# A change to a kernel

A Trainium2 kernel in raw Bass. Each change is traced through the code before it is run; then its result is given, and at the end why.

## The inputs

From the reference program:

~~~python
D_MODEL = 1024
BATCH = 1
SEQ = 512
DEPTH = 2
N_EVEN = (DEPTH + 1) // 2
N_ODD = DEPTH // 2
QBLK = 128
EPS = 1e-6
MASK_VALUE = -1e30
A_WIDTH = D_MODEL // 2
A_HEAD_DIM = 64
A_HEADS = A_WIDTH // (2 * A_HEAD_DIM)
B_WIDTH = D_MODEL - A_WIDTH
POOL_WINDOWS = (2, 4, 8, 16)
B_GROUPS = len(POOL_WINDOWS)
B_GROUP_DIM = B_WIDTH // B_GROUPS
AB_IN = 3 * A_WIDTH + B_WIDTH
C_HEAD_DIM = 64
C_Q_HEADS = D_MODEL // C_HEAD_DIM
C_KV_HEADS = 2
C_GROUP = C_Q_HEADS // C_KV_HEADS
C_WINDOW = 128
C_IN = (C_Q_HEADS + 2 * C_KV_HEADS) * C_HEAD_DIM
D_FF = 2816
CONV_W = 3
DEPTH_2 = 1
HEAD_DIM = 64
SSD_HEADS = 16
SSD_GROUPS = 2
SSD_STATE = 128
SSD_CONV = 4
SSD_CHUNK = 128
SSD_WIDTH = SSD_HEADS * HEAD_DIM
SSD_BC_WIDTH = SSD_GROUPS * SSD_STATE
SSD_XBC_WIDTH = SSD_WIDTH + 2 * SSD_BC_WIDTH
FOX_HEADS = 16
FOX_WIDTH = FOX_HEADS * HEAD_DIM
Q_BLOCK = 128
MIX_WIDTH = SSD_WIDTH + FOX_WIDTH
FFN_CONV = 3
NORM_EPS = 1e-6
Z_END = SSD_WIDTH
XBC_END = Z_END + SSD_XBC_WIDTH
def setup_inputs(seed=0):
    out = dict(first_inputs(seed))
    for name, value in second_inputs(seed + 1).items():
        if name != "x":
            out[name + "_2"] = value
    return out
def setup_inputs(seed=0):
    import zlib
    import numpy as np
    out = dict(_drawn_inputs(seed))
    spreads = {}
    factors = {'a_q_norm': 4.448,
     'a_k_norm': 5.637,
     'a_sub_norm': 4.216,
     'c_norm': 7.07,
     'c_q_norm': 8.0,
     'c_k_norm': 8.0,
     'f_norm': 2.944,
     'f_conv_b': 2.929,
     'norm_mix_w_2': 4.262,
     'ssd_conv_b_2': 21.406,
     'ssd_norm_w_2': 35.686,
     'fox_q_norm_w_2': 32.381,
     'fox_k_norm_w_2': 27.299,
     'norm_ffn_w_2': 17.483,
     'ffn_conv_b_2': 18.109,
     'c_sinks': 8.0,
     'ssd_d_2': 64.0}
    for name, (base, spread) in spreads.items():
        noise = np.random.default_rng([zlib.crc32(name.encode()), seed]).standard_normal(out[name].shape)
        drawn = base * np.exp(spread * noise) if base else spread * noise
        out[name] = jnp.asarray(drawn.astype(out[name].dtype))
    for name, factor in factors.items():
        out[name] = (out[name] * factor).astype(out[name].dtype)
    return out
~~~

## The kernel

This version passes the check below. Parts that the changes do not touch are left out, as marked.

~~~python
from contextlib import ExitStack
import concourse.bass as bass
from concourse import mybir
F32 = mybir.dt.float32
F32R = mybir.dt.float32r
BF16 = mybir.dt.bfloat16
ALU = mybir.AluOpType
ACT = mybir.ActivationFunctionType
P = 128
T = 512
D = 1024
DC = D // P
# ... lines 13 to 47 left out
PHASES = [
# ... lines 49 to 54 left out
    ("F2_U0", 12, 8, 2), ("F2_D0", 8, 12, 1), ("F2_U1", 10, 8, 2), ("F2_D1", 8, 10, 1),
# ... lines 56 to 106 left out
def slab_columns(a, i):
    s = a + 2 * i if isinstance(i, int) else a
# ... lines 109 to 119 left out
def blocks_program(nc, weights, xt, params, consts, scratch, out):
    with ExitStack() as ctx:
        def sem(name):
            return ctx.enter_context(nc.semaphore(name))
        place = [-(-nc.sbuf_base // 32) * 32]
        def at(name, cols, dt=F32, offset=None):
            off = place[0] if offset is None else offset
            t = nc.alloc_sbuf_tensor_at(name, [P, cols], dt, offset=off)
            if offset is None:
                place[0] += -(-cols * 4 // 32) * 32
            return t
        x = at("x", DC * T)
        xn_hi, xn_lo = at("xn_hi", DC * T, F32R), at("xn_lo", DC * T, F32R)
        mix_at = place[0]
        mix_hi, mix_lo = at("mix_hi", DC * T, F32R), at("mix_lo", DC * T, F32R)
# ... lines 135 to 161 left out
        psum = ctx.enter_context(nc.psum_tensor("banks", [P, 8, T], F32))
        def chunk(t, c, lo=0, hi=T):
            return t[:, bass.ds(c * T + lo, hi - lo)]
# ... lines 165 to 176 left out
        sq_q, sq_k, sq_o = chunk(tn, 0), chunk(tn, 1), chunk(tn, 2)
        sq_high, sq_rest = [chunk(more_r, 1), chunk(more_r, 2)], [chunk(tn_r, 0), chunk(tn_r, 1)]
        A_SPLIT, C_SPLIT, X_SPLIT = (4, 5), (3, 5, 6, 8), tuple(range(4, 16))
        sub_rs = chunk(more, 0)
        neg_max, row_sum, row_inv = small[:, 0:8], small[:, 8:16], small[:, 16:24]
        lam_s, lam_e, neg_lam, sub_g = small[:, 24:26], small[:, 26:28], small[:, 28:29], small[:, 29:30]
        qg = small[:, 30:33]
        neg_sink = small[:, 34:50]
        consts_in, masks_in = sem("consts_in"), sem("masks_in")
        gains_in, params_in, late_params_in = sem("gains_in"), sem("params_in"), sem("late_params_in")
        raw_first, hi_first, lo_first = [sem(f"raw_first{q}") for q in range(4)], sem("hi_first"), sem("lo_first")
        h_scaled = sem("h_scaled")
        x_in = [sem(f"x_in{q}") for q in range(5)]
        sq_second, hi_half = sem("sq_second"), sem("hi_half")
        raw_in = [sem("raw_in0"), sem("raw_in1")]
        hi_done, lo_done = sem("hi_done"), sem("lo_done")
        mm_done = sem("mm_done")
        banks_read = sem("banks_read")
        x_added, sq_done, sq_summed = sem("x_added"), sem("sq_done"), sem("sq_summed")
        stat_done, rs_ready = sem("stat_done"), sem("rs_ready")
        t_hi, xn_ready = sem("t_hi"), sem("xn_ready")
        conv_init, conv_done = sem("conv_init"), sem("conv_done")
        silu_done, prod_done, hid_hi_done, hid_lo_done = sem("silu_done"), sem("prod_done"), sem("hid_hi_done"), sem("hid_lo_done")
        act_self, dve_self = sem("act_self"), sem("dve_self")
        setup_done, lam_sum, lam_exp = sem("setup_done"), sem("lam_sum"), sem("lam_exp")
        pair_ready = sem("pair_ready")
        d_high, d_rest, c_high, c_rest = sem("d_high"), sem("d_rest"), sem("c_high"), sem("c_rest")
        f_high, f_rest = sem("f_high"), sem("f_rest")
        d_sq, d_stat, d_rs, d_qk = sem("d_sq"), sem("d_stat"), sem("d_rs"), sem("d_qk")
        d_turned_v, d_v = sem("d_turned_v"), sem("d_v")
        d_scored, d_max, d_exp, d_fin = sem("d_scored"), sem("d_max"), sem("d_exp"), sem("d_fin")
        d_pt, d_copied, d_pv, d_out = sem("d_pt"), sem("d_copied"), sem("d_pv"), sem("d_out")
        pooled_done, pool_mm, pool_high, pool_low = sem("pooled_done"), sem("pool_mm"), sem("pool_high"), sem("pool_low")
        sub_sq, sub_stat, sub_done, sub_scaled = sem("sub_sq"), sem("sub_stat"), sem("sub_done"), sem("sub_scaled")
        sub_high, sub_low, sub_last = sem("sub_high"), sem("sub_low"), sem("sub_last")
        cum_in = [sem("cum_in0"), sem("cum_in1")]
        x_scaled_in = sem("x_scaled_in")
        x_init, x_taps, x_silu, z_silu = sem("x_init"), sem("x_taps"), sem("x_silu"), sem("z_silu")
        dtf_ready, dtf_exp, cs_ready, cs_stored = sem("dtf_ready"), sem("dtf_exp"), sem("cs_ready"), sem("cs_stored")
        a_exp = sem("a_exp")
        turned, taken = sem("turned"), sem("taken")
        decays = sem("decays")
        cb_done, cb_taken = sem("cb_done"), sem("cb_taken")
        xd_ready, st_done, st_taken = sem("xd_ready"), sem("st_done"), sem("st_taken")
        acs_in = [sem("acs_in0"), sem("acs_in1")]
        grow_ready, seg_ready, decay_ready, score_ready, c_ready = sem("grow_ready"), sem("seg_ready"), sem("decay_ready"), sem("score_ready"), sem("c_ready")
        y_done, y_taken, gated = sem("y_done"), sem("y_taken"), sem("gated")
        g_sq, g_sum, g_stat = sem("g_sq"), sem("g_sum"), sem("g_stat")
        stored = sem("stored")
        unit_done, unit_read = sem("unit_done"), sem("unit_read")
        g_rs, g_scaled, g_hi = sem("g_rs"), sem("g_scaled"), sem("g_hi")
        mix_first, mix_second = sem("mix_first"), sem("mix_second")
        x_spilled = [sem("x_spilled0"), sem("x_spilled1")]
        f_in = [sem("f_in0"), sem("f_in1")]
        f_cum = [sem("f_cum0"), sem("f_cum1")]
        f_sq, f_stat, f_rs, f_qk = sem("f_sq"), sem("f_stat"), sem("f_rs"), sem("f_qk")
        f_turned_v, f_v = sem("f_turned_v"), sem("f_v")
        f_scored, f_max, f_exp, f_fin = sem("f_scored"), sem("f_max"), sem("f_exp"), sem("f_fin")
        f_pt, f_copied, f_pv, f_hi, f_out = sem("f_pt"), sem("f_copied"), sem("f_pv"), sem("f_hi"), sem("f_out")
        c_sq, c_stat, c_rs, c_qk = sem("c_sq"), sem("c_stat"), sem("c_rs"), sem("c_qk")
        c_turned_v, c_v = sem("c_turned_v"), sem("c_v")
        c_scored, c_max, c_exp, c_fin = sem("c_scored"), sem("c_max"), sem("c_exp"), sem("c_fin")
        c_pt, c_copied, c_pv, c_hi, c_out = sem("c_pt"), sem("c_copied"), sem("c_pv"), sem("c_hi"), sem("c_out")
        class Self:
            def __init__(self, eng, s):
                self.eng, self.s, self.n = eng, s, 0
            def mark(self, ins):
                ins.then_inc(self.s, 1)
                self.n = self.n + 1
            def wait(self):
                self.eng.wait_ge(self.s, self.n)
            def loop(self, n, body, per, head=0, tail=0):
                at = []
                def counted(i):
                    if not (isinstance(i, int) and i < head):
                        if not at:
                            at.append(self.n)
                        self.n = at[0] - head * per + i * per
                    body(i)
                    if isinstance(i, int) and head <= i < n - tail:
                        assert self.n == at[0] + (i + 1 - head) * per, (self.n, per)
                pairs(self.eng, n, counted, head, tail)
                if not tail:
                    self.n = at[0] + (n - head) * per
        run_sum, soft = chunk(att, 0), chunk(att, 1)
        raw_v, u_exp = chunk(att, 2), chunk(att, 3)
        ln_v, one_u, diff_u = chunk(att, 12), chunk(att, 13), chunk(att, 14)
        xdt = att[:, 4 * T:12 * T].rearrange("p (j f) -> p j f", j=4)
        b_tok = big[:, 20 * T:22 * T].rearrange("p (j f) -> p j f", j=4)
        cb = [chunk(big, 22), chunk(big, 23)]
        state = [chunk(att, 12 + j) for j in range(3)]
        xd = chunk(att, 15)
        acs = [chunk(att, 0), chunk(att, 1)]
        seg = [chunk(att, 2), chunk(att, 3), chunk(tn, 2), chunk(more, 0)]
        grow = [rs, rsk]
        c_grow = [chunk(tn, 0), chunk(tn, 1), chunk(more, 1), chunk(more, 2)]
# ... lines 273 to 367 left out
        def _(sp):
            for q, (k0, k1) in enumerate(FIRST_PIECES):
                cols = slice(k0 * T, k1 * T)
                sp.dma_start(x[:, cols], xt[:, cols]).then_inc(x_in[q], 16)
                part = slice(k0 * 2 * P, k1 * 2 * P)
                sp.dma_start(raw[:, part], weights[0:P, part]).then_inc(raw_first[q] if q < 4 else raw_in[0], 16)
            def late_loads():
                sp.dma_start(con[:, MASKS_AT:NCON], consts[:, MASKS_AT:NCON]).then_inc(masks_in, 16)
                sp.dma_start(par[:, LATE_AT:NPAR], params[:, LATE_AT:NPAR]).then_inc(late_params_in, 16)
            def slab(a, i, cols):
                if not (isinstance(i, int) and a + 2 * i < 2):
                    sp.wait_ge(lo_done, a + 2 * i - 1)
                sp.dma_start(raw[:, (a % 2) * SLAB:(a % 2) * SLAB + cols],
                             weights[bass.ds((a + 2 * i) * P, P), 0:cols]).then_inc(raw_in[a % 2], 16)
            def stream(name, lo=0, hi=None):
# ... lines 383 to 388 left out
                if n:
                    pairs(sp, n, body)
# ... lines 391 to 395 left out
            for step in order:
                if step == "A":
                    slab(1, 0, slab_columns(1, 0))
                    sp.dma_start(con[:, 0:MASKS_AT], consts[:, 0:MASKS_AT]).then_inc(consts_in, 16)
                    sp.dma_start(par[:, GAINS_AT:LATE_AT], params[:, GAINS_AT:LATE_AT]).then_inc(params_in, 16)
# ... lines 401 to 407 left out
                elif step == "S":
# ... lines 409 to 413 left out
                    def decay_row(h):
                        if h < 2:
                            sp.wait_ge(turned, 1)
                        else:
                            sp.wait_ge(seg_ready, 4 * (h - 1))
                            sp.wait_ge(grow_ready, h - 1)
                        sp.dma_start(acs[h % 2], scratch[h:h + 1, :].to_broadcast([P, T])).then_inc(acs_in[h % 2], 16)
                    def spill(s, m):
                        v = 2 * (s - xi) + m
                        sp.wait_ge(unit_read, unit_of(s, m) + 1)
                        sp.dma_start(spilled(v), stage[v % 2]).then_inc(x_spilled[v % 2], 16)
                    def fetch(it, whiches=(0, 1, 2)):
                        for w in whiches:
                            v = 6 * (it // 2) + 2 * w + it % 2
                            sp.wait_ge(x_spilled[v % 2], 16 * (v // 2 + 1))
                            sp.dma_start(f_qkv[it % 2][w], spilled(v)).then_inc(f_in[it % 2], 16)
                    def cums(it):
                        for m in range(2):
                            if it == 0 and m == 0:
                                sp.wait_ge(g_stat, 1)
                            elif it == 0:
                                sp.wait_ge(score_ready, SSD_HEADS)
                            elif it == 1 and m == 0:
                                sp.wait_ge(mix_second, 4)
                            elif it == 1:
                                sp.wait_ge(g_scaled, 4)
                            else:
                                sp.wait_ge(f_max, 8 * (it - 1))
                            sp.dma_start(f_bias[it % 2][m], scratch[32 + 2 * it + m:33 + 2 * it + m, :].to_broadcast([P, T])).then_inc(f_cum[it % 2], 16)
                    for s in (z, z + 1):
                        load(s)
                    sp.wait_ge(cs_ready, 1)
                    sp.dma_start(scratch[0:48, :], run_sum[0:48, :]).then_inc(cs_stored, 16)
                    load(z + 2)
                    sp.wait_ge(cs_stored, 16)
                    decay_row(0)
                    decay_row(1)
                    for t in range(S_STEPS):
                        h, part = head_step(t)
                        q, r = pair_step(t)
                        if S_PREP - 2 <= t < S_PREP:
                            decay_row(t - S_PREP + 4)
                        if r in (1, 2) and 2 * q + 3 + r < SSD_HEADS:
                            decay_row(2 * q + 3 + r)
                        if t >= 2:
                            for s in S_FILL[1][t - 2]:
                                load(s + 3)
                        if t >= 1:
                            for s, m in S_FILL[2][t - 1]:
                                if s >= xi:
                                    spill(s, m)
                        if (h, part) == (12, 1):
                            sp.wait_ge(cb_done, 2)
                            sp.wait_ge(st_done, 6)
                            fetch(0)
                        if (h, part) == (14, 1):
                            sp.wait_ge(c_ready, SSD_HEADS)
                            fetch(1, (0, 1))
                        if t == S_PREP + 2 * SSD_HEADS:
                            cums(0)
                    for s in S_FILL[1][S_STEPS - 2] + S_FILL[1][S_STEPS - 1]:
                        load(s + 3)
                    sp.wait_ge(g_scaled, 8)
                    fetch(1, (2,))
                    for s, m in S_FILL[2][S_STEPS - 1]:
                        spill(s, m)
                    cums(1)
                    for g in range(X_STEPS + 2):
                        it = g // 3
                        if g % 3 == 0 and it < X_PAIRS - 2:
                            sp.wait_ge(f_qk, 2 * it + 2)
                            sp.wait_ge(f_turned_v, it + 1)
                            fetch(it + 2)
                        if g % 3 == 0 and 1 <= it < X_PAIRS - 1:
                            cums(it + 1)
                        if g >= 2:
                            for s in X_FILL[1][g - 2]:
                                if s + 3 < xo + 4:
                                    load(s + 3)
# ... lines 493 to 501 stand in the diff
        def _(pool):
            def sum_squares(base):
                for c in range(1, DC if base else DC // 2):
                    n = base // DC * (DC - 1) + c
                    pool.wait_ge(sq_done, base + c + 1)
                    if n > 1:
                        pool.wait_ge(sq_summed, n - 1)
                    pool.tensor_tensor(chunk(sq, 0), chunk(sq, 0), chunk(sq, c), ALU.add).then_inc(sq_summed, 1)
            sum_squares(0)
            for step in order:
                if step == "A":
                    for n in range(2 * A_HEADS):
                        it, which = n // 2, n % 2
                        if it < 2:
                            pool.wait_ge(banks_read, which + 1)
                        else:
                            pool.wait_ge(unit_read, 2 * which + it - 1)
                        if n >= 2:
                            pool.wait_ge(d_stat, n - 1)
                        q = chunk(big, 4 * which + it)
                        pool.tensor_tensor((sq_q, sq_k)[which], q, q, ALU.mult).then_inc(d_sq, 1)
                        if n in A_SPLIT:
                            pool.wait_ge(d_sq, n + 1)
                            pool.wait_ge(d_high, A_SPLIT.index(n) + 1)
                            pool.tensor_tensor(sq_rest[which], (sq_q, sq_k)[which], sq_high[which].bitcast(F32), ALU.subtract).then_inc(d_rest, 1)
                    for h in range(A_HEADS - 1):
                        pool.wait_ge(d_out, h + 1)
                        if h:
                            pool.wait_ge(sub_stat, h)
                        pool.tensor_tensor(sq_o, chunk(big, h), chunk(big, h), ALU.mult).then_inc(sub_sq, 1)
                        pool.wait_ge(sub_high, h + 1)
                        pool.tensor_tensor(a_sub_lo(h), chunk(big, h), a_sub_hi(h).bitcast(F32), ALU.subtract).then_inc(sub_low, 1)
                    sum_squares(8)
                elif step == "C":
                    for n in range(1 + C_PAIRS):
                        c = 8 if n == 0 else n - 1
                        pool.wait_ge(unit_read, UNITS_BEFORE[FIRST["C_Q0"]] + c + 1 if n else UNITS_BEFORE[FIRST["C_KV"]] + 1)
                        if n == 0:
                            pool.wait_ge(xn_ready, 24)
                        if n >= 2:
                            pool.wait_ge(c_stat, n - 1)
                        pool.tensor_tensor((sq_q, sq_k)[n % 2], chunk(big, c), chunk(big, c), ALU.mult).then_inc(c_sq, 1)
                    sum_squares(24)
                elif step == "S":
                    def group_sum(c):
                        n = c - 1 - c // 4
# ... lines 548 to 551 left out
                        pool.tensor_tensor(first, first, chunk(big, 12 + c), ALU.add).then_inc(g_sum, 1)
# ... lines 553 to 587 left out
        def _(pe):
            def slab(a, i, k_n, m_n, hi, lo, waits=None, between=None):
                p = a % 2
                s = a + 2 * i
                if not (isinstance(s, int) and s == 0):
                    pe.wait_ge(lo_done, s + 1)
                if not isinstance(s, int):
# ... lines 595 to 625 left out
            def linear(name, hi, lo, waits, stats=None):
                a, n, (k, m) = FIRST[name], NSLAB[name], KM[name]
                def body(i):
                    slab(a, i, k, m, hi, lo, waits if isinstance(i, int) and i == 0 else None)
                    first = stats is not None and isinstance(i, int) and i == 0
# ... lines 631 to 637 left out
            def down(name, hb):
# ... lines 639 to 645 left out
                def body(i):
                    if not (isinstance(i, int) and i == 0):
# ... lines 648 to 667 left out
            def stat(base):
                if base == 0:
                    pe.wait_ge(consts_in, 16)
                pe.wait_ge(sq_summed, (base // DC + 1) * (DC - 1))
# ... lines 672 to 1040 left out
            def c_stage():
                def first_slab(s):
# ... lines 1043 to 1048 left out
                    for k in range(DC):
# ... lines 1050 to 1056 left out
                        for m in range(2):
                            last = product(k, m, w_hi, xl, stop=(k == DC - 1))
                            if k == DC - 1:
# ... lines 1060 to 1161 left out
        def _(act):
            me = Self(act, act_self)
            made = set()
            def hi(a, i):
                s = a + 2 * i
                if isinstance(s, int) and (s >= last_slab or s in made):
# ... lines 1168 to 1170 left out
                if not isinstance(s, int):
# ... lines 1172 to 1174 left out
                sl = slice(p * SLAB, p * SLAB + slab_columns(a, i))
# ... lines 1176 to 1180 left out
            def add(name, x_base=None, gain=None):
# ... lines 1182 to 1184 left out
                def body(i):
                    if gain is not None:
                        for j in range(2):
# ... lines 1188 to 1190 left out
                            act.wait_ge(x_added, x_base + c + 1)
# ... lines 1192 to 1209 left out
            def ffn_up(name, conv, conv_b, c_base, n_base):
                a, n = FIRST[name], NSLAB[name]
                it_n = n // 2
                def body(i):
                    for j in range(2):
                        if j == 1 or (isinstance(i, int) and i == 0):
                            hi(a + j + 1, i)
                        if j == 0 and isinstance(i, int) and i == 0 and name[3:] == "U0":
                            token_norm()
                        for m in range(2):
                            c = c_base + 22 * j + 2 * i + m
                            act.wait_ge(h_scaled, 2 * n_base + 4 * i + 2 * j + m + 1)
                            if j == 0 and not (isinstance(i, int) and i == 0 and n_base == 0):
# ... lines 1223 to 1225 left out
                    if not (isinstance(i, int) and i == it_n - 1):
# ... lines 1227 to 1230 left out
                    if isinstance(i, int) and i == it_n - 1:
                        hi(a + 3, i)
                        made.add(a + 3 + 2 * i)
# ... lines 1234 to 1237 left out
            def ffn(f, x_base, gain):
# ... lines 1239 to 1242 left out
                add(f"{f}_D0")
                ffn_up(f"{f}_U1", conv, conv_b, cb + 12, nb + 12)
                add(f"{f}_D1", x_base + 8, gain)
# ... lines 1246 to 1349 left out
            def hi_piece(s, q, n, each=None):
                sl = slice(s % 2 * SLAB + slab_columns(s, 0) * q // n, s % 2 * SLAB + slab_columns(s, 0) * (q + 1) // n)
# ... lines 1352 to 1360 left out
            def c_stage():
# ... lines 1362 to 1421 left out
                for n in range(2):
                    if n:
                        hi(o + 4, 0)
                    for c in range(4 * n, 4 * n + 4):
                        act.wait_ge(unit_read, UNITS_BEFORE[o + 2] + c + 1)
                        next_input(c, ("f_norm", DC))
# ... lines 1428 to 1442 left out
            def ssd():
# ... lines 1444 to 1519 left out
                for c in range(4, DC):
# ... lines 1521 to 1588 left out
                        square_high(2 * ((g + 1) // 3 + 1) + (g + 1) % 3)
                high(X_PAIRS - 1)
                hi(xo + 3, 0)
                for n in range(2):
                    if n:
                        hi(xo + 4, 0)
                    for c in range(4 * n, 4 * n + 4):
                        act.wait_ge(unit_read, UNITS_BEFORE[xo + 2] + c + 1)
                        next_input(c, ("ffn_norm", 0))
            def gates():
                hi(FIRST["S_DTF"] + 1, 0)
                token_norm()
                hi(FIRST["S_DTF"] + 2, 0)
                act.wait_ge(dtf_ready, 1)
                me.mark(act.activation(u_exp[0:48, :], raw_v[0:48, :], ACT.Abs))
                me.wait()
                act.activation(u_exp[0:48, :], u_exp[0:48, :], ACT.Exp, scale=-1.0).then_inc(dtf_exp, 1)
                act.activation(a_col[0:48, :], pcol("a_log")[0:48, :], ACT.Exp).then_inc(a_exp, 1)
            act.dma_start(par[:, 0:GAINS_AT], params[:, 0:GAINS_AT]).then_inc(gains_in, 16)
            act.preload_act_table_set("natural_log_exp_and_others")
            act.wait_ge(gains_in, 16)
            for q, (k0, k1) in enumerate(FIRST_PIECES):
                act.wait_ge(x_in[q], 16)
                for c in range(k0, k1):
                    act.activation(chunk(xn_hi, c), chunk(x, c), ACT.Identity, scale=pcol("ab_norm", c)).then_inc(t_hi, 1)
                part = slice(k0 * 2 * P, k1 * 2 * P)
                act.wait_ge(raw_first[q] if q < 4 else raw_in[0], 16)
                act.activation(w_hi[:, part], raw[:, part], ACT.Identity).then_inc(hi_first if q < 4 else hi_done, 1)
            for c in range(DC):
                if c == 1:
                    hi_piece(1, 0, 2, hi_half)
                    hi_piece(1, 1, 2)
                act.activation(chunk(sq, c), chunk(x, c), ACT.Square).then_inc(sq_done, 1)
            act.wait_ge(consts_in, 16)
            for step in order:
                if step == "A":
                    act.wait_ge(params_in, 16)
                    a_stage()
                elif step == "C":
                    c_stage()
                elif step == "S":
                    gates()
                    xbc()
                    ssd()
                    x_stage()
# ... lines 1634 to 1639 stand in the diff
            split_ahead = set()
            def lo(a, i):
                s = a + 2 * i
                if isinstance(s, int) and (s >= last_slab or s in split_ahead):
                    return
                p = a % 2
                sl = slice(p * SLAB, p * SLAB + slab_columns(a, i))
                dve.wait_ge(hi_done, s + 1)
                dve.tensor_tensor(w_lo[:, sl], raw[:, sl], w_hi[:, sl].bitcast(F32), ALU.subtract).then_inc(lo_done, 1)
            def next_low(base, c, gain):
                name, g0 = gain
                dve.wait_ge(t_hi, base + c + 1)
                dve.scalar_tensor_tensor(out=chunk(xn_lo, c), in0=chunk(x, c), scalar=pcol(name, g0 + c), in1=chunk(xn_hi, c).bitcast(F32),
                                         op0=ALU.mult, op1=ALU.subtract).then_inc(xn_ready, 1)
            def add(name, base=None, gain=None):
                a, n, (k, m_n) = FIRST[name], NSLAB[name], KM[name]
                def body(i):
# ... lines 1657 to 1662 stand in the diff
                            last.then_inc(x_added, 1)
                        dve.wait_ge(x_added, x_count[0] + (2 * i + j + 1) * m_n)
                        dve.sem_inc(banks_read, 1)
                        if gain is not None:
                            for m in range(m_n):
                                c = (2 * i + j) * m_n + m
                                if c:
                                    next_low(base, c - 1, gain)
                pairs(dve, n // 2, body, head=n // 2 if gain is not None else 1, tail=0 if gain is not None else 1)
                if gain is not None:
                    next_low(base, DC - 1, gain)
                x_count[0] += n * m_n
            x_count = [0]
            def ffn_up(name, conv, c_base, n_base, n_rs=None):
                a, n = FIRST[name], NSLAB[name]
                def body(i):
                    for j in range(2):
                        if j == 1 or (isinstance(i, int) and i == 0):
                            lo(a + j + 1, i)
                        if n_rs is not None and j == 0 and isinstance(i, int) and i == 0:
                            dve.wait_ge(rs_ready, n_rs + 1)
                        dve.wait_ge(mm_done, PLAIN_BEFORE[a + j] + 2 * i + 1)
                        for m in range(2):
                            dve.tensor_tensor(chunk(scaled_h, 2 * j + m), psum[:, 2 * ((a + j) % 2) + m, :], token_rs[:, :], ALU.mult).then_inc(h_scaled, 1)
                        dve.wait_ge(h_scaled, 2 * n_base + 4 * i + 2 * j + 2)
                        dve.sem_inc(banks_read, 1)
                        for m in range(2):
                            c = c_base + 22 * j + 2 * i + m
                            t = 2 * j + m
                            bank = chunk(scaled_h, t)
                            dve.wait_ge(conv_init, 2 * n_base + 4 * i + t + 1)
                            me.mark(dve.scalar_tensor_tensor(
                                out=chunk(tmp, t, 1), in0=bank[:, 0:T - 1], scalar=pcol(conv, 3 * c + 1),
                                in1=chunk(tmp, t, 1), op0=ALU.mult, op1=ALU.add))
                            me.wait()
                            dve.scalar_tensor_tensor(
                                out=chunk(tmp, t, 2), in0=bank[:, 0:T - 2], scalar=pcol(conv, 3 * c),
                                in1=chunk(tmp, t, 2), op0=ALU.mult, op1=ALU.add).then_inc(conv_done, 1)
                    lo(a + 3, i)
                    if isinstance(i, int) and i == n // 2 - 1:
                        split_ahead.add(a + 3 + 2 * i)
                    dve.wait_ge(conv_done, 2 * n_base + 4 * i + 4)
                    for m in range(2):
                        dve.wait_ge(silu_done, n_base + 2 * i + m + 1)
# ... lines 1707 to 1712 left out
            def ffn(f, n_rs, base=None, gain=None):
# ... lines 1714 to 1716 left out
                add(f"{f}_D0")
                ffn_up(f"{f}_U1", conv, cb + 12, nb + 12)
                add(f"{f}_D1", base, gain)
            def a_stage():
# ... lines 1721 to 1725 left out
                def evacuate(s, m):
# ... lines 1727 to 1733 left out
                    dve.tensor_tensor(chunk(x, c), c_bank(u), chunk(x, c), ALU.add).then_inc(unit_read, 1)
                def lambdas():
                    dve.wait_ge(late_params_in, 16)
                    for j in range(2):
                        dve.tensor_tensor_reduce(
                            out=small[:, 96:160], in0=pcol("a_lambda", 128 * j, 64), in1=pcol("a_lambda", 128 * j + 64, 64),
                            scale=1.0, scalar=0.0, op0=ALU.mult, op1=ALU.add, accum_out=lam_s[:, j:j + 1]).then_inc(lam_sum, 1)
                        dve.wait_ge(lam_sum, j + 1)
                def neg_lambda():
# ... lines 1743 to 1745 left out
                    me.mark(dve.tensor_scalar(neg_lam, neg_lam, -(0.8 - 0.6), None, ALU.add))
# ... lines 1747 to 1755 left out
                def maxima(g):
# ... lines 1757 to 1761 left out
                    for m in range(2):
                        n = 2 * (g % 4) + m
                        dve.wait_ge(d_scored, 2 * g + m + 1)
                        dve.tensor_tensor_reduce(
                            out=a_prob(m, g)[:, 0:w], in0=psum[:, 4 + m, 0:w], in1=bias[it % 2][:, T - w:T], scale=-1.0,
                            scalar=3e38, op0=ALU.add, op1=ALU.min, accum_out=neg_max[:, n:n + 1]).then_inc(d_max, 1)
                def finish(g):
# ... lines 1769 to 1777 left out
                    dve.scalar_tensor_tensor(out=p0, in0=p0, scalar=row_inv[:, n:n + 1], in1=p1,
                                             op0=ALU.mult, op1=ALU.add).then_inc(d_fin, 1)
                def output(it):
                    dve.wait_ge(d_pv, 4 * it + 4)
                    dve.tensor_copy(chunk(big, it), psum[:, 0, :]).then_inc(d_out, 1)
# ... lines 1783 to 1793 left out
                for c in range(DC // 2 + 1, DC):
                    dve.wait_ge(sq_done, c + 1)
                    if c > DC // 2 + 1:
                        dve.wait_ge(sq_second, c - DC // 2 - 1)
                    dve.tensor_tensor(chunk(sq, DC // 2), chunk(sq, DC // 2), chunk(sq, c), ALU.add).then_inc(sq_second, 1)
                dve.wait_ge(sq_second, DC // 2 - 1)
                dve.wait_ge(sq_summed, DC // 2 - 1)
                dve.tensor_tensor(chunk(sq, 0), chunk(sq, 0), chunk(sq, DC // 2), ALU.add).then_inc(sq_summed, DC // 2)
# ... lines 1802 to 1819 left out
                for g in range(A_STEPS + 2):
# ... lines 1821 to 1825 left out
                    if g % 4 == 2 and it:
                        output(it - 1)
# ... lines 1828 to 1863 left out
                next_low(8, DC - 1, ("f_norm", 0))
            def lo_piece(s, q, n, half=None):
                sl = slice(s % 2 * SLAB + slab_columns(s, 0) * q // n, s % 2 * SLAB + slab_columns(s, 0) * (q + 1) // n)
# ... lines 1867 to 1873 left out
            def c_stage():
                def evacuate(s, m):
# ... lines 1876 to 1880 left out
                    else:
                        c = 4 * ((s - FIRST["C_O"]) % 2) + m
                        dve.wait_ge(unit_read, u)
                        dve.tensor_tensor(chunk(x, c), c_bank(u), chunk(x, c), ALU.add).then_inc(unit_read, 1)
# ... lines 1885 to 1899 left out
                def maxima(r):
# ... lines 1901 to 1904 left out
                        dve.wait_ge(c_pt, 2 * r - 2)
                    for m in range(2):
                        dve.wait_ge(c_scored, 2 * r + m + 1)
                        for b, i, w in c_blocks(r):
                            dve.tensor_tensor_reduce(
                                out=c_prob(m, r, b)[:, 256 - w:256], in0=psum[:, 4 + m, 256 * b + 256 - w:256 * b + 256],
                                in1=c_bias[it % 2][:, 256 * m + 256 - w:256 * m + 256], scale=-1.0,
                                scalar=neg_sink[:, 2 * it + m:2 * it + m + 1], op0=ALU.add, op1=ALU.min,
                                accum_out=neg_max[:, 2 * i + m:2 * i + m + 1]).then_inc(c_max, 1)
                def finish(r):
                    n = 4 * (r % 2)
                    dve.wait_ge(c_exp, 4 * r + 4)
                    me.mark(dve.reciprocal(row_inv[:, n:n + 4], row_sum[:, n:n + 4]))
                    me.wait()
                    for m in range(2):
                        for b, i, w in c_blocks(r):
                            pr = c_prob(m, r, b)[:, 256 - w:256]
                            last = dve.tensor_scalar(pr, pr, row_inv[:, 2 * i + m:2 * i + m + 1], None, ALU.mult)
                        last.then_inc(c_fin, 1)
                def square_rest(n):
                    dve.wait_ge(c_sq, n + 1)
                    dve.wait_ge(c_high, C_SPLIT.index(n) + 1)
                    dve.tensor_tensor(sq_rest[n % 2], (sq_q, sq_k)[n % 2], sq_high[n % 2].bitcast(F32), ALU.subtract).then_inc(c_rest, 1)
                def output(it):
                    dve.wait_ge(c_hi, it + 1)
                    dve.tensor_tensor(c_lo_chunk(it), psum[:, 2, :], c_hi_chunk(it).bitcast(F32), ALU.subtract).then_inc(c_out, 1)
                q, o = FIRST["C_Q"], FIRST["C_O"]
                lo(FIRST["C_Q0"], 0)
                dve.wait_ge(rs_ready, 3)
                evacuate(FIRST["C_KV"], 0)
                evacuate(FIRST["C_KV"], 1)
                lo(q, 0)
                evacuate(FIRST["C_Q0"], 0)
                scaled(0)
                lo(q + 1, 0)
                scaled(1)
                alibi(0, 0)
                alibi(0, 1)
                evacuate(q, 0)
                sink_columns(0)
                evacuate(q, 1)
                for r in range(C_ROUNDS + 2):
                    if 1 <= r <= C_ROUNDS:
                        finish(r - 1)
                    if r % 2 == 0 and 0 < r < C_ROUNDS:
# ... lines 1950 to 1960 stand in the diff
                    for s, m, done in C_UNIT_STEPS:
                        if done == r - 1 and done >= 0:
                            evacuate(s, m)
                    for s, g0, n in C_FILL:
                        if n < 4 and r == g0 + 1:
                            lo_piece(s + 1, 0, 1)
                        elif n >= 4 and g0 + 1 <= r < g0 + 3:
                            lo_piece(s + 1, r - g0 - 1, 2)
                for s, m, done in C_UNIT_STEPS:
                    if done == C_ROUNDS + 1:
                        evacuate(s, m)
                output(C_PAIRS - 1)
                lo(o + 3, 0)
                for n in range(2):
                    if n:
                        lo(o + 4, 0)
                    for m in range(4):
                        evacuate(o + 2 + n, m)
                        if 4 * n + m:
                            next_low(24, 4 * n + m - 1, ("f_norm", DC))
                next_low(24, DC - 1, ("f_norm", DC))
            def xbc():
                a = FIRST["S_XBC"]
                for n in range(NSLAB["S_XBC"]):
                    dve.wait_ge(mm_done, PLAIN_BEFORE[a + n + 1])
                    for m in range(2):
                        dve.tensor_tensor(chunk(att, 4 + 2 * (n % 2) + m), psum[:, 2 * ((a + n) % 2) + m, :], token_rs[:, :], ALU.mult).then_inc(x_scaled_in, 1)
                    dve.wait_ge(x_scaled_in, 2 * n + 2)
                    dve.sem_inc(banks_read, 1)
                    for m in range(2):
                        c, t = 2 * n + m, 2 * (n % 2) + m
                        bank = chunk(att, 4 + t)
                        dve.wait_ge(x_init, c + 1)
                        for back in (1, 2, 3):
                            ins = dve.scalar_tensor_tensor(
                                out=chunk(tmp, t, back), in0=bank[:, 0:T - back], scalar=pcol("ssd_conv", 4 * c + 3 - back),
                                in1=chunk(tmp, t, back), op0=ALU.mult, op1=ALU.add)
                            if back < 3:
                                me.mark(ins)
                                me.wait()
                            else:
                                ins.then_inc(x_taps, 1)
                        if m == 0:
                            lo(a + n + 2, 0)
                            if n == NSLAB["S_XBC"] - 1:
# ... lines 2006 to 2024 left out
            def gates():
# ... lines 2026 to 2028 left out
                r = slice(0, 48)
# ... lines 2030 to 2034 left out
                dve.tensor_scalar(raw_v[r, :], raw_v[r, :], pcol("dtf_bias")[r, :], ccol("sign")[r, :], ALU.add, ALU.mult).then_inc(dtf_ready, 1)
                lo(a + 2, 0)
            r = slice(0, 48)
            s_u, s_sq, poly = one_u[r, :], diff_u[r, :], ln_v[r, :]
            def softplus_ratio():
                dve.wait_ge(dtf_exp, 1)
                in_turn(dve.tensor_scalar(poly, u_exp[r, :], 2.0, None, ALU.add))
# ... lines 2042 to 2046 left out
            def softplus_terms(orders):
                for n in orders:
                    in_turn(dve.scalar_tensor_tensor(out=poly, in0=poly, scalar=1.0 / n, in1=s_sq, op0=ALU.add, op1=ALU.mult))
            def softplus_sum():
                in_turn(dve.scalar_tensor_tensor(out=poly, in0=poly, scalar=1.0, in1=s_u, op0=ALU.add, op1=ALU.mult))
                in_turn(dve.tensor_scalar(raw_v[r, :], raw_v[r, :], 0.0, None, ALU.max))
                in_turn(dve.scalar_tensor_tensor(out=soft[r, :], in0=poly, scalar=2.0, in1=raw_v[r, :], op0=ALU.mult, op1=ALU.add))
            def running_sums():
# ... lines 2055 to 2057 left out
                dve.tensor_tensor_scan(run_sum[r, :], ccol("scan_keep", 0, T)[r, :], diff_u[r, :], 0.0, ALU.mult, ALU.add).then_inc(cs_ready, 1)
            def ssd():
# ... lines 2060 to 2091 left out
                def segment(h):
# ... lines 2093 to 2095 left out
                    for j in range(4):
                        s_ = slice(j * P, (j + 1) * P)
                        dve.tensor_scalar(seg[h % 4][:, s_], acs[h % 2][:, s_], cs_t[:, j, h:h + 1], 0.0, ALU.subtract, ALU.min).then_inc(seg_ready, 1)
                def taken_y(c):
                    dve.wait_ge(y_done, 2 * c + 2)
                    dve.scalar_tensor_tensor(out=chunk(big, c), in0=chunk(big, c), scalar=pcol("ssd_d", c), in1=psum[:, 5 + c % 2, :],
                                             op0=ALU.mult, op1=ALU.add).then_inc(y_taken, 1)
# ... lines 2103 to 2118 left out
                def next_state(g, j):
# ... lines 2120 to 2127 left out
                    dve.tensor_tensor(state[j], state[j], psum[:, st_bank(g, j), :], ALU.add).then_inc(st_taken, 1)
# ... lines 2129 to 2197 left out
                for c in range(4, DC):
# ... lines 2199 to 2207 left out
            def x_stage():
# ... lines 2209 to 2212 left out
                def evacuate(s, m):
# ... lines 2214 to 2217 left out
                    dve.tensor_tensor(chunk(x, c), c_bank(u), chunk(x, c), ALU.add).then_inc(unit_read, 1)
                def maxima(r):
# ... lines 2220 to 2226 left out
                    for m in range(2):
                        dve.wait_ge(f_scored, 2 * r + m + 1)
                        for i, col, w in f_blocks(r):
                            dve.tensor_tensor_reduce(
                                out=f_prob(m, r)[:, col:col + w], in0=psum[:, 4 + m, col:col + w], in1=f_bias[it % 2][m][:, 0:w], scale=-1.0,
                                scalar=3e38, op0=ALU.add, op1=ALU.min, accum_out=neg_max[:, 2 * i + m:2 * i + m + 1]).then_inc(f_max, 1)
# ... lines 2233 to 2247 left out
                def output(it):
                    dve.wait_ge(f_hi, it + 1)
                    dve.tensor_tensor(f_out_lo(it), psum[:, 0, :], f_out_hi(it).bitcast(F32), ALU.subtract).then_inc(f_out, 1)
# ... lines 2251 to 2258 left out
                for g in range(X_STEPS + 2):
# ... lines 2260 to 2266 left out
                    if g == 0:
                        for c in range(4, DC):
                            gated_low(c)
                    if g % 3 == 2 and it >= 1:
                        output(it - 1)
# ... lines 2272 to 2282 left out
                output(X_PAIRS - 1)
# ... lines 2284 to 2291 left out
                next_low(40, DC - 1, ("ffn_norm", 0))
            def pool_group(g):
# ... lines 2294 to 2296 left out
                me.mark(dve.tensor_tensor_scan(run, ccol("one").to_broadcast([P, T]), u, 0.0, ALU.mult, ALU.add))
# ... lines 2298 to 2318 left out
            for q, (k0, k1) in enumerate(FIRST_PIECES):
                part = slice(k0 * 2 * P, k1 * 2 * P)
# ... lines 2321 to 2340 left out
def _chunks(np, w, cols, m):
    k = w.shape[0] // P
    return w[:, cols].reshape(k, P, len(cols)).transpose(1, 0, 2).reshape(P, k * len(cols))
def _weights(np, a):
    slabs = []
    def put(w, cols):
        s = _chunks(np, w, np.asarray(cols), None)
# ... lines 2348 to 2357 left out
    def ffn(up, down):
        c = 0
        for half in HALF:
# ... lines 2361 to 2363 left out
            for n in range(DC):
# ... lines 2365 to 2393 left out
def _params(np, a):
    def cols(v):
# ... lines 2396 to 2408 left out
    parts = {
        "ab_norm": cols(a["ab_norm"]), "c_norm": cols(a["c_norm"]), "f_norm": cols(a["f_norm"]),
        "mix_norm": cols(a["norm_mix_w_2"]), "ffn_norm": cols(a["norm_ffn_w_2"]),
        "f_conv": np.concatenate([taps(a["f_conv"][0]), taps(a["f_conv"][1])], axis=1),
        "f_conv_b": cols(a["f_conv_b"]), "ffn_conv": taps(a["ffn_conv_w_2"][0]), "ffn_conv_b": cols(a["ffn_conv_b_2"]),
        "ssd_conv": taps(a["ssd_conv_w_2"][0]), "ssd_conv_b": cols(a["ssd_conv_b_2"]),
        "ssd_norm": cols(a["ssd_norm_w_2"]), "ssd_d": cols(np.repeat(a["ssd_d_2"].reshape(-1), 64)),
        "a_q": twice(a["a_q_norm"]), "a_k": twice(a["a_k_norm"]), "c_q": twice(a["c_q_norm"]), "c_k": twice(a["c_k_norm"]),
        "x_q": twice(a["fox_q_norm_w_2"]), "x_k": twice(a["fox_k_norm_w_2"]),
        "a_sub": a["a_sub_norm"].reshape(P, 1), "b_scale": cols(a["b_scale"]), "sinks": wide(a["c_sinks"].reshape(-1)[np.array(C_HEADS)]),
# ... lines 2419 to 2446 left out
def kernel(**inputs):
# ... lines 2448 to 2452 left out
    arrays = {
        "weights": _weights(np, a),
        "xt": np.ascontiguousarray(x.reshape(T, DC, P).transpose(2, 1, 0).reshape(P, DC * T)),
# ... lines 2456 to 2461 left out
    out = nc.dram_tensor("out", (P, DC * T), F32, kind="ExternalOutput").ap()
# ... lines 2463 to 2465 left out
    return y.reshape(P, DC, T).transpose(2, 1, 0).reshape(1, T, D)
~~~

## The check

Each version is built for the chip and then run in the instruction-level simulator with its race detector on. The run must end, and the outputs must be finite and agree with the reference within bounds. A version can fail by a data race, a semaphore race, a deadlock, NaN or inf, wrong values, a read of memory that it has not written, or a refusal by the build. The simulator fills memory that was never written with NaN and refuses most reads of bytes that still belong to an earlier tile.

## Change 1, to the kernel above

~~~diff
--- before.py
+++ after.py
@@ -493,9 +493,13 @@
                 else:
                     ffn(step)
             last = 48
-            for q in range(4):
+            for q in range(3):
                 sp.wait_ge(x_added, last - DC + 2 * q + 2)
                 cols = slice(2 * q * T, 2 * (q + 1) * T)
+                sp.dma_start(out[:, cols], x[:, cols]).then_inc(stored, 16)
+            for n in range(2):
+                sp.wait_ge(x_added, last - 1 + n)
+                cols = slice(6 * T + n * T, 7 * T + n * T // 2)
                 sp.dma_start(out[:, cols], x[:, cols]).then_inc(stored, 16)
             sp.wait_ge(stored, 4 * 16)
         @block.gpsimd
@@ -1634,6 +1638,9 @@
                 else:
                     xb, gain = {"F0": (0, ("c_norm", 0)), "F1": (16, ("mix_norm", 0)), "F2": (32, None)}[step]
                     ffn(step, xb, gain)
+            act.wait_ge(x_added, 49)
+            act.dma_start(out[:, 15 * T // 2:8 * T], x[:, 15 * T // 2:8 * T]).then_inc(stored, 16)
+            act.wait_ge(stored, 6 * 16)
         @block.vector
         def _(dve):
             me = Self(dve, dve_self)
@@ -1657,6 +1664,11 @@
                     for j in range(2):
                         lo(a + j + 1, i)
                         dve.wait_ge(mm_done, PLAIN_BEFORE[a + j] + 2 * i + 1)
+                        if name == "F2_D1" and isinstance(i, int) and i == n // 2 - 1 and j == 1:
+                            for lo_, hi_ in ((0, T // 2), (T // 2, T)):
+                                dve.tensor_tensor(chunk(x, DC - 1, lo_, hi_), psum[:, 2 * ((a + j) % 2), lo_:hi_], chunk(x, DC - 1, lo_, hi_),
+                                                  ALU.add).then_inc(x_added, 1)
+                            return
                         for m in range(m_n):
                             c = (2 * i + j) * m_n + m
                             last = dve.tensor_tensor(chunk(x, c), psum[:, 2 * ((a + j) % 2) + m, :], chunk(x, c), ALU.add)
@@ -1950,11 +1962,13 @@
                         sink_columns(r // 2)
                     if r % 2 == 1 and (r + 1) // 2 + 2 in C_SPLIT:
                         square_rest((r + 1) // 2 + 2)
+                    if r == 10:
+                        output(r // 2 - 2)
                     if r < C_ROUNDS:
                         maxima(r)
                     if r % 2 == 1 and r // 2 + 1 < C_PAIRS:
                         scaled(1 + r // 2 + 1)
-                    if r % 2 == 0 and r >= 4:
+                    if r % 2 == 0 and r >= 4 and r != 10:
                         output(r // 2 - 2)
                     if r // 2 + 1 < C_PAIRS:
                         alibi(r // 2 + 1, r % 2)
~~~

### Trace

1. The diff, in order.
 - SP tail: three double-chunk stores instead of four, then two stores of `6T:7T` and `7T:7.5T`, each counting `stored`. `sp.wait_ge(stored, 4 * 16)` stays.
 - ACT tail: wait for `x_added` 49, store `7.5T:8T` counting `stored`, wait for 96.
 - DVE `add`: the last chunk of `F2_D1` is added in two halves, each raising `x_added`, followed by `return`.
 - DVE `c_stage`: at `r == 10`, `output(3)` precedes `maxima(10)`. It touches PSUM bank 2, `c_hi` and `c_out`.

2. Does the new branch fire once, on the last chunk? The row `("F2_D1", 8, 10, 1)` gives n = 8 slabs and m = 1. F2 passes gain None, so `pairs(dve, n // 2, body, head=1, tail=1)` runs over 4 trips, with first and last as Python ints. Trip i=0 handles c=0,1. A middle trip takes the old path. At i=3, j=0 gives c=6 by the old path, and j=1 takes the branch with c=7 = `DC - 1`. The halves are 0:256 and 256:512 of bank `2 * ((a + 1) % 2)`, exactly the old m=0 bank. Shapes agree, and the halves neither overlap nor omit a column. A VectorE add with one PSUM input and one SBUF input is legal.

3. What does `return` skip? It skips the final `dve.wait_ge(x_added, ...)`, `dve.sem_inc(banks_read, 1)` and the `gain` block. The gain block is inactive here. The bank release would serve a later slab, but F2_D1's last slab is the end of the phase list, as `last = 48` indicates. `x_count[0] += n * m_n` still runs after `pairs`. `mm_done` is still waited before the branch, so PE has finished the bank. Nothing printed needs the missing `banks_read`.

4. Are the `x_added` thresholds right? The old stores waited for 42, 44, 46 and 48. In the new version q=0,1,2 wait for 42, 44 and 46, covering chunks 0 to 5. Then n=0 waits for `last - 1` = 47 and takes chunk 6. For n=1 the wait is 48, and the slice runs from 7T = 3584 to 7T+256 = 3840. ACT waits for 49 and takes `15*T//2` = 3840 to 4096. On DVE, trip i=3, j=0 ends with a wait for 47, so the halves raise 48 and then 49. The Trainium skill states that VectorE's queue is strict FIFO and that engine-attached updates fire on completion. Hence 48 stands for the first half and 49 for the second, and no store reads an unwritten column.

5. Is the moved output safe on DVE? `output(3)` runs `dve.wait_ge(c_hi, 4)`, reads bank 2 and the high part, and raises `c_out`. It keeps its wait and its order relative to the other outputs, which run at r=8 for it=2 and at r=12 for it=4. So the `c_out` numbering remains monotone, and `r != 10` prevents a second call at r=10. At r=4 and at the final `output(C_PAIRS - 1)` nothing changes.

6. Can the move make a cycle? Pair 3 covers rounds 6 and 7. `finish(7)` runs at r=8, two trips earlier, and `finish(9)` has already run at r=10. `maxima(10)` itself contains `dve.wait_ge(c_pt, 2 * r - 2)`, that is 18, although its guarding lines are left out. A cycle would require ACT to put the high part of pair 3 behind the exponentials of round 10, or PE to put that pair's product behind something awaiting `maxima(10)`. The ACT and PE loops of `c_stage` are left out. Nothing printed shows such a dependency, so this remains a residual risk, not a finding.

7. Now `stored`. The increments are 16 each from SP stores q=0, q=1, q=2, n=0 and n=1, plus 16 from ACT's store: six DMAs, 96 in total. SP issues five stores without waiting between them, then executes `sp.wait_ge(stored, 4 * 16)`. Which increments meet 64? In the old code exactly four existed, so 64 meant all of them. Now any mixture of partial completions across six can reach 64. For example, stores 0 to 3 may fill it, or stores 0, 1, 2 and 4, or ACT's store may replace one of SP's.

8. Does an order close that? The Trainium skill's DMA page says completion is not FIFO per issuing engine, and that two in-flight DMAs sharing a semaphore can satisfy a threshold with the later one's early engine completions. SP's five stores share one queue, but that gives no completion order. ACT's store is issued from another queue, ordered only after `x_added` reaches 49. That does not order it against SP's wait. No line on SP waits for 80 or 96.

9. Does ACT's own wait repair it? `act.wait_ge(stored, 6 * 16)` needs all six, so that wait is unambiguous and the kernel as a whole does not end before all data has landed. The values in `out` would therefore be right. SP's wait is still a separate instruction whose threshold falls inside the range of unordered increments. The other multi-DMA waits use a count of every in-flight DMA or a semaphore per slot: `x_in[q]` and `raw_first[q]` are one per piece, and `acs_in`, `x_spilled` and `f_in` are split by parity. The spills on one parity reuse `stage[v % 2]`, so those are meant to be serialised. SP's 64 has no such arrangement.

10. Other checks on the tail: the stores read disjoint columns of `x` and write disjoint columns of `out`, so there is no data race among them. ACT's DMA from its hardware queue is legal. All six increments arrive, so neither wait can hang.

11. Weighing: the split of the last chunk and its thresholds hold, and the moved `output(3)` is only a possible deadlock through unseen lines. The leftover 64 against 96 unordered increments is present on every schedule, and the race detector looks for exactly a wait that different increments can meet. The forecast is a semaphore race on `stored` at SP's final wait. The chief doubt is that the wait guards nothing further.

Verdict before the run: it fails with a semaphore race (chance of passing: 22 in 100).

### Result

The version failed with a semaphore race.

~~~text
SemaphoreRace: SP (I-14631) waits for semaphore $208 stored >= 64, which can be met by SP (I-786) (incremented it to 16), SP (I-788) (incremented it to 32), SP (I-790) (incremented it to 48), SP (I-792) (incremented it to 64) and also by SP (I-790) (incremented it to 48), SP (I-792) (incremented it to 64), SP (I-794) (incremented it to 80), Activation (I-10882) (incremented it to 96): on hardware the wait may pass after either.
~~~

## Trying a fix

Step 7 found this fault: `stored >= 64` at I-14631 can be met with SP's I-786 to I-792, or with a set including I-794 and Activation's I-10882, out of 96. SP's final wait must count all six stores, as ACT's already does.

~~~diff
--- before.py
+++ after.py
@@ -502,5 +502,5 @@
                 cols = slice(6 * T + n * T, 7 * T + n * T // 2)
                 sp.dma_start(out[:, cols], x[:, cols]).then_inc(stored, 16)
-            sp.wait_ge(stored, 4 * 16)
+            sp.wait_ge(stored, 6 * 16)
         @block.gpsimd
         def _(pool):
~~~

Five SP stores and one ACT store raise `stored` by 16 each, so 96 is reached only after all six have landed, and both final waits become unambiguous. ACT issues its store before its own wait, and SP issues five before its wait, so neither blocks the other. The remaining risk is a second fault hidden by the first, chiefly a cycle from `output(3)` ahead of `maxima(10)` through left-out lines, or a wrong value there. That weighs little. Chance of passing: 90 in 100.

The patched version passed the check.

The run confirms that waiting for the full 96 on SP clears the semaphore race, and that the moved `output(3)` and the split last chunk pass with it; the patched version was not run on a chip. It cures the fault. SP's final wait now also covers ACT's store, which ACT's own wait already covered, and no printed SP line follows it. No part of the change is given up.

## Why change 1 failed

A wait on a semaphore shared by DMAs in flight together names a definite set only when it needs every increment, or when the remaining increments are ordered after the wait or after those it counted. The Trainium skill's DMA page supports this: completion is not FIFO per issuing engine. Before the change, SP's four stores were the only increments of `stored`, so 64 meant all of them.

On a chip, the failing version's SP wait could pass before its stores land, but no printed line after it uses that data, and `act.wait_ge(stored, 6 * 16)` still needs all six. So the output looks safe there (not run on a chip).

The trace in hindsight. The cause was reached. Step 7 decided it, step 8 closed the escape by completion order, and step 9 rightly noted that ACT's wait for 96 keeps the result whole.

One clause of step 7 is false: SP does wait between its stores, on `x_added` before each one. None of those waits is on `stored`, so the step's conclusion stands.

Recounted: `x_added` 47, 48, 49 and columns 3584, 3840, 4096 in step 4 agree with the code.

Step 6 rested on left-out ACT and PE lines; the patched version keeps the moved `output(3)` and passes, which settles in the simulator that it does not deadlock. Step 3's skipped `banks_read` is likewise kept in the patched version.

To carry over. When a change adds DMAs to a semaphore, recompute every wait on it: with stores in flight together, a threshold below the sum of all the increments does not say which stores have completed, unless the increments left over are ordered after the wait or after those it counted.
